# Two hybrid layers: delta rule, convolution, memory attention and stick-breaking attention

A Trainium2 kernel in raw Bass, and a series of changes to it. Each change is traced through the code, then its result is given.

The Sync engine streams weight chunks of 256 rows into a ring of six `raw` slots; the Scalar engine copies each to a rounded high part `whi` and the Vector engine stores the remainder in `wlo`, in rings of seven. The Tensor engine multiplies these with activations split the same way into `xhi` and `xlo`, three products per pair, and accumulates each job in one of two pairs of PSUM banks. The mixers (delta rule, convolution, memory attention, stick-breaking attention) use four more banks, `M`. `make_plan` gives every step a position, each engine but Sync walks the same list and runs the steps it has a function for, and counting semaphores order the engines among one another. At the end of a layer the Vector engine adds the output jobs to the residual in `hid`, which the Sync engine finally stores.

## The inputs

The reference program's inputs, by name, type and shape:

~~~text
x: float32 [1, 256, 2048]
mem: float32 [1, 256, 2048]
mem_norm_g: float32 [2048]
w_mem_kv: float32 [2048, 2048]
mem_k_norm_g: float32 [256]
ev_norm_g: float32 [1, 2048]
ev_w_in: float32 [1, 2048, 9232]
ev_conv_qkv: float32 [1, 4, 3072]
ev_a_log: float32 [1, 8]
ev_dt_bias: float32 [1, 8]
ev_dn_norm_g: float32 [1, 128]
ev_dw_w: float32 [1, 31, 1024]
ev_dw_b: float32 [1, 1024]
ev_ln_g: float32 [1, 1024]
ev_ln_b: float32 [1, 1024]
ev_q_norm_m: float32 [1, 256]
ev_w_out: float32 [1, 3072, 2048]
od_norm_g: float32 [1, 2048]
od_w_in: float32 [1, 2048, 10240]
od_q_norm_c: float32 [1, 128]
od_k_norm_c: float32 [1, 128]
od_q_norm_m: float32 [1, 256]
od_w_out: float32 [1, 3072, 2048]
~~~

## The kernel

This version passes the check below. Parts that the changes do not touch are left out, as marked.

~~~python
import math
import concourse.bass as bass
from concourse import mybir
from contextlib import ExitStack
F32 = mybir.dt.float32
F32R = mybir.dt.float32r
BF16 = mybir.dt.bfloat16
ALU = mybir.AluOpType
ACT = mybir.ActivationFunctionType
AX = mybir.AxisListType
D = 2048
S = 256
T = 2
KT = D // 128
DNW, CVW, MW, SBW = 1024, 1024, 1024, 2048
H_DN, H_MEM, H_SB = 8, 4, 16
EPS = 1e-6
NEG = -1.0e30
CONV, TAPS = 4, 31
Q0, K0, V0, ZA0, BA0 = 0, DNW, 2 * DNW, 3 * DNW, 4 * DNW
GA0 = BA0 + 2 * H_DN
GB0 = GA0 + CVW
# ... lines 23 to 25 left out
JOBS = []
# ... lines 27 to 47 left out
F_OA, F_MEM, F_OB, F_OM, F_H, F_ODD = 16, 24, 40, 48, 56, 72
_jobs()
J_ZB, J_QM, J_ZM, J_OA, J_MEM, J_OB, J_OM, J_ODIN, J_ODOUT = 12, 14, 16, 18, 22, 26, 30, 34, 54
ADDED = [j for j in range(len(JOBS)) if JOBS[j][0] in ("ev_out", "od_out")]
COPIED = [j for j in range(len(JOBS)) if j not in ADDED]
# ... lines 53 to 58 left out
NCH = _n
JOB_OF = [j for j in range(len(JOBS)) for _ in range(JOBS[j][3] // 2)]
LOW, HIGH = list(range(8)), list(range(8, 16))
SLOT = 6 * (LOW + HIGH)
def fills_of(j):
    return range(JOBS[j][4], JOBS[j][4] + JOBS[j][3])
LAST_CHUNK = {}
for _j in range(len(JOBS)):
    for _i, _f in enumerate(fills_of(_j)):
        LAST_CHUNK[_f] = CH0[_j] + _i // 2 + 1
def chunks_before_fill(n):
    before = [m for m in range(n) if SLOT[m] == SLOT[n]]
    return LAST_CHUNK[before[-1]] if before else 0
VEC = [("ev_norm_g", 16), ("mem_norm_g", 16), ("od_norm_g", 16), ("mem_k_norm_g", 2), ("ev_q_norm_m", 2),
       ("od_q_norm_m", 2), ("ev_dn_norm_g", 1), ("od_q_norm_c", 1), ("od_k_norm_c", 1), ("ev_dw_b", 8),
       ("ev_ln_g", 8), ("ev_ln_b", 8)]
VCOL = {}
_n = 0
for _name, _c in VEC:
    VCOL[_name] = _n
    _n += _c
NVEC = _n
V_CONV = 128
V_DW = 256
NV = 512
RAWS, RING, AHEAD = 6, 7, 4
FIRST = 4
DN_STEP = 3.5
CONV_STEP = (1.15, 1.0, 1.35)
PSLOT = dict(zip(range(J_OA), (0, 1, 2, 3, 0, 1, 2, 3, 0, 1, 2, 3, 0, 1, 2, 3, 0, 1)))
PSLOT.update({J_MEM: 0, J_MEM + 1: 1})
PSLOT.update({j: (j - J_ODIN) % 4 for j in range(J_ODIN, J_ODOUT)})
J_Q, J_K, J_V, J_GLU, J_ZA = (0, 6), (1, 7), (2, 8), (3, 9), (5, 11)
def make_plan(last_job):
    placed = []
    def stream(k, pos, items):
        for step, cost in items:
            if step == "at":
                pos = max(pos, cost)
                continue
            if step == "wait":
                pos += cost
                continue
            placed.append((int(pos), k, len(placed), step))
            pos += cost
        return pos
    def after(j):
        return CH0[j + 1] + 3
    def deltanet(g):
        h0 = 4 * g
        s = []
        for h in range(h0, h0 + 4):
            s += [(("dnT", h), .2), (("dnC", h), 1.2), (("dnS", h), .9), (("dnU", h), DN_STEP - 2.1)]
            s += [(("dnB", h - 1), .1)] if h > h0 else []
        s += [("wait", 1), (("dnB", h0 + 3), 1), (("dnV", g), 2), (("dnR", g), 2.2)]
        s += [(("dnG", h), 1) for h in range(h0, h0 + 4)]
        a, b = 2 * g, 2 * g + 1
        s += [("wait", .5), (("d4x", 7 * a), 1)]
        for l in range(7):
            s += [(("d4y", 7 * a + l), 0), (("d4x", 7 * b + l), 1 if l else 1.6)]
            s += [(("d4y", 7 * b + l), 0 if l < 6 else 1)] + ([(("d4x", 7 * a + l + 1), 1)] if l < 6 else [])
        for n in range(11):
            now = [("d5" + "abcde"[n - 2 * q], h0 + q) for q in range(4) if 0 <= n - 2 * q < 5]
            s += [(st, 0) for st in now[:-1]] + [(now[-1], 1)]
        last = [(("d6", g), 1)] + [(("gate", h), .25) for h in range(h0, h0 + 4)]
        return s, last + [("wait", 1)] + [(("d7", h), 2 - 1.2 * g) for h in range(h0, h0 + 4)]
    for c in range(NCH):
        stream(7 if c < 16 else 0, max(-1, c - min(AHEAD, 2 + c // 4)), [(("split", c), 0)])
    stream(0, -1, [(("xt", n), 0) for n in range(2)])
    for n in range(2, KT):
        stream(0, n // 2 - 2, [(("xt", n), 0)])
    stream(0, 4, [(("vec", 0), 0)])
    stream(0, 6, [(("rstd", 0), 0)])
    stream(0, RING + 1, [(("baw", 0), 1), (("ba", 0), 2), (("bat", 0), 4), (("bas", 0), 0)])
    work, last = deltanet(0)
    p = stream(1, after(J_V[0]), work)
    stream(1, p, last)
    work, last = deltanet(1)
    start = max(int(p) + 2, after(J_V[1]))
    p = stream(1, start, work)
    for g in range(2):
# ... lines 140 to 162 left out
    def attend(n0):
# ... lines 164 to 167 left out
        return s
    stream(4, max(p, after(J_MEM + 3) - 2), attend(0))
    for k in range(8):
        stream(5, CH0[J_OA] + k // 2 - 2, [(("mf", F_OA + k), 0)])
        stream(5, CH0[J_OB] + k // 2 - 3, [(("mf", F_OB + k), 0)])
        stream(5, CH0[J_OM] + k // 2 - 1, [(("mf", F_OM + k), 0)])
        stream(5, CH0[J_MEM] + k - 2, [(("xt", F_MEM + 2 * k), 0), (("xt", F_MEM + 2 * k + 1), 0)])
        stream(5, CH0[J_ODOUT] + k // 2 - 2, [(("mf", F_ODD + k), 0)])
        stream(5, CH0[J_ODOUT] + k // 2 + 4, [(("mf", F_ODD + 8 + k), 0)])
        stream(5, CH0[J_ODOUT + 8] + k // 2 - 1, [(("mf", F_ODD + 16 + k), 0)])
    stream(5, CH0[J_MEM] + 6, [(("rstd", 1), 0)])
    for k in range(KT):
        b = k // 4
        stream(5, max(CH0[J_OM + 1 + b] + (1 if b < 3 else 0), CH0[J_ODIN - 1] + (k - 8) // 2 + 1),
               [(("xt", F_H + k), 0)])
    stream(5, CH0[J_ODIN] + 1, [(("rstd", 2), 0)])
    stream(6, CH0[J_ODIN] + 4, [(("sbk", 0), 0)])
    p = 0
    for g in range(4):
        s = [(("sbn", g), 4)] + [(("sbT", h), 1) for h in range(4 * g, 4 * g + 4)]
        s += [("at", after(J_ODIN + 4 * g + 3)), (("tab", g), 0)]
        for h in range(4 * g, 4 * g + 4):
            s += [(("sbz", h), 0), (("zT", 16 + h), 2), (("sbe", h), 1), (("sbc", h), 1), (("sbo", h), 0)]
        p = stream(6, max(p, after(J_ODIN + 4 * g + 1)), s)
    p = stream(6, max(p + 1, after(J_ODIN + 17)), [(("mqs", 2), 1.5), (("mqs", 3), 1.5)]
               + [(("mqT", dt), .5) for dt in range(8, 16)])
    stream(4, after(J_ODIN + 18), [(("zT", n), 1) for n in range(32, 36)])
    stream(4, after(J_ODIN + 19), [(("zT", n), 1) for n in range(36, 40)])
    p = stream(6, max(p, after(J_ODIN + 19)), attend(4))
    for j in range(len(JOBS)):
        late = 5 if j == J_GLU[1] + 1 else 0 if j in (J_ODIN - 1, len(JOBS) - 1) else 1
        stream(-1, CH0[j + 1] + late, [(("evac", j), 0)])
    plan = []
    placed.sort(key=lambda q: q[:3])
    at = 0
    for c in range(NCH):
        while at < len(placed) and placed[at][0] <= c:
            plan.append(placed[at][3])
            at += 1
        plan.append(("chunk", c))
    plan += [q[3] for q in placed[at:]]
    if last_job < len(JOBS):
        stop = plan.index(("evac", last_job - 1)) + 1
        plan = [q for q in plan[:stop] if not (q[0] in ("chunk", "split") and q[1] >= CH0[last_job])
                and not (q[0] == "xt" and q[1] >= F_H)]
    return plan
def prog(nc, x, mem, vecs, w, a_log, dt_bias, out, last_job=len(JOBS)):
# ... lines 215 to 218 left out
    with ctx:
        def sb(name, shape, dt=F32):
            return ctx.enter_context(nc.sbuf_tensor(name, shape, dt))
        def sem(name):
            return ctx.enter_context(nc.semaphore(name))
        raw = sb("raw", [128, RAWS, 2, 512])
        whi = sb("whi", [128, RING, 2, 512], F32R)
        wlo = sb("wlo", [128, RING, 2, 512], F32R)
        xhi = sb("xhi", [128, 16, S], F32R)
        xlo = sb("xlo", [128, 16, S], F32R)
        hid = sb("hid", [128, T, D])
        proj = sb("proj", [128, 4, T, 512])
        reg = sb("reg", [128, 4096])
        cvr = sb("cvr", [128, 10, S])
        mix = sb("mix", [128, 24, S])
        scr = sb("scr", [128, 1024])
        ident = sb("ident", [128, 128])
        ones = sb("ones", [128, 128])
        upto = sb("upto", [128, 128])
        shut = sb("shut", [128, 2, 128], BF16)
        identb = sb("identb", [128, 128], BF16)
        vt = sb("vt", [128, NV])
        qgain = sb("qgain", [128, 1])
        rows = sb("rows", [24, 2, 128])
        ssq = sb("ssq", [128, 3, T])
        rstd = sb("rstd", [128, 3, T])
        mhalf = sb("mhalf", [128, 16])
        ba = sb("ba", [128, T, 2 * H_DN])
        alog = sb("alog", [128, H_DN])
        dtb = sb("dtb", [128, H_DN])
        beta = sb("beta", [128, T, H_DN])
        halfb = sb("halfb", [128, T, H_DN])
# ... lines 251 to 295 left out
        beyond, valid = mflat[:, 21 * S:21 * S + 384], mflat[:, 21 * S + 384:24 * S]
        vrow = pflat[:, 0:512].rearrange("p (a n) -> p a n", a=4)
        wba = reg[:, 0:256].rearrange("p (k n) -> p k n", k=16)
        bar = reg[0:2 * H_DN, 256:512]
        bah = whi[:, RING - 1, 0, 0:256].rearrange("p (k n) -> p k n", k=16)
        bal = wlo[:, RING - 1, 0, 0:256].rearrange("p (k n) -> p k n", k=16)
        def psum(name):
            return ctx.enter_context(nc.psum_tensor(name, [128, 512], F32))
        pj = [[psum(f"job{a}{t}") for t in range(T)] for a in range(2)]
        M = [psum(f"mixer{i}") for i in range(4)]
        s_gain = sem("x_gain_loaded")
        s_vrow = sem("vector_rows_loaded")
        s_small = sem("small_inputs_loaded")
        s_xin = [sem(f"x_columns_loaded{b}") for b in range(4)]
        s_min = sem("mem_loaded")
        s_xre = sem("x_loaded_again")
        s_raw = [sem(f"raw_chunk_loaded{i}") for i in range(RAWS)]
        s_out = sem("output_stored")
        s_hi = sem("chunk_high_parts")
        s_lo = sem("chunk_remainders")
        s_pe = sem("chunks_multiplied")
        s_evA = sem("job_results_copied")
        s_evD = sem("job_results_added")
        s_xp = sem("rows_transposed")
        s_xh = sem("fill_high_parts")
        s_xl = sem("fill_remainders")
        s_const = sem("constants_made")
        s_vp = sem("vectors_transposed")
# ... lines 324 to 438 left out
        def evac_done(j):
            if j in ADDED:
                return s_evD, ADDED.index(j) + 1
            return s_evA, COPIED.index(j) + 1
# ... lines 443 to 457 left out
        def inv_count(i):
            return 7 * (i // 14) + i % 7 + 1
# ... lines 460 to 510 left out
        def gain(name, c):
            return vt[:, VCOL[name] + c:VCOL[name] + c + 1]
        def xt_gain(n):
            return (gain("ev_norm_g", n) if n < F_OA else gain("mem_norm_g", n - F_MEM) if n < F_OB
                    else gain("od_norm_g", n - F_H))
        def turned(n):
            return n + 1 if n < F_OA else n - F_MEM + 17 if n < F_OB else n - F_H + 33
        def mix_tile(n):
            return n - F_OA if n < F_MEM else n - F_OB + 8 if n < F_H else n - F_ODD
# ... lines 520 to 528 left out
        def halves(m, par, l):
            return m[:, par, :, :].rearrange("p m n -> p (m n)").rearrange("p (b c r) -> p b c r", c=2, r=1 << l)
        def dn_source(c):
            return (M[0][:, S:2 * S], M[0][:, 0:S], M[1][:, 0:S])[c]
        def dn_tile(h, c):
            return (8 + h, h, 16 + h)[c]
        mm = nc.tensor.matmul
        act = nc.scalar.activation
        vec = nc.vector
        MQJOB = [J_QM, J_QM + 1, J_ODIN + 16, J_ODIN + 17, J_MEM, J_MEM + 1]
        MQSLOT = [2, 3, 0, 1, 0, 1]
# ... lines 540 to 542 left out
        def _(sp):
            def load_chunk(c):
                j = JOB_OF[c]
                name, r0, c0, _, _ = JOBS[j]
                r = r0 + 256 * (c - CH0[j])
                if c >= RAWS:
                    sp.wait_ge(s_lo, c - RAWS + 1)
                sp.dma_start(raw[:, c % RAWS, :, :], w[name][r:r + 256, c0:c0 + 512].rearrange("(k p) n -> p k n", p=128)
                             ).then_inc(s_raw[c % RAWS], 16)
            sources = vecs(vrow)
            sp.dma_start(sources[0][0], sources[0][1]).then_inc(s_gain, 16)
            for b in range(FIRST):
                sp.dma_start(hid[:, :, 512 * b:512 * b + 512],
                             x[:, 512 * b:512 * b + 512].rearrange("(t p) d -> p t d", p=128)).then_inc(s_xin[b], 16)
                load_chunk(b)
            for dst, src in sources[1:]:
                sp.dma_start(dst, src).then_inc(s_vrow, 16)
            sp.dma_start(wba, w["ev_in"][:, BA0:BA0 + 16].rearrange("(k p) n -> p k n", p=128),
                         allow_slow_non_contiguous=True).then_inc(s_small, 16)
            sp.dma_start(alog[:, :], a_log.partition_broadcast(128)).then_inc(s_small, 16)
            sp.dma_start(dtb[:, :], dt_bias.partition_broadcast(128)).then_inc(s_small, 16)
            for c in range(FIRST, nch):
                load_chunk(c)
            stores = 0
            for b in range(4):
                j = last_job - 4 + b
                sp.wait_ge(*evac_done(j))
                sp.dma_start(out[:, 512 * b:512 * b + 512].rearrange("(t p) d -> p t d", p=128),
                             hid[:, :, 512 * b:512 * b + 512]).then_inc(s_out, 16)
                stores += 16
            sp.wait_ge(s_out, stores)
        @block.gpsimd
        def _(gp):
            own = [0]
            def link(ins):
                own[0] += 1
                ins.then_inc(s_poolq, 1)
                gp.wait_ge(s_poolq, own[0])
            def keep(t, pattern, base, mult, op, fill):
                link(nc.gpsimd.affine_select(out=t, in_=t, compare_op=op, fill=fill, base=base,
                                             pattern=pattern, channel_multiplier=mult))
# ... lines 584 to 603 left out
            def power(out_, in_, n, done):
                nc.gpsimd.tensor_tensor(out_, in_, mhalf[:, 0:n], ALU.pow).then_inc(done, 1)
            def do_rstd(src):
                gp.wait_ge(s_ms, src + 1)
                power(rstd[:, src, :], ssq[:, src, :], T, s_rstd)
            def do_dnB(h):
# ... lines 610 to 634 left out
            def do_d6(g):
                gp.wait_ge(s_oms, g + 1)
                power(oms[:, g, :], oms[:, g, :], 8, s_opw)
            def mq_power(i, n):
                gp.wait_ge(s_mqm, n)
                power(qss[:, i, :], qss[:, i, :], 4, s_mqr)
            def do_sbk(_):
                gp.wait_ge(s_xl, F_H)
                link(nc.gpsimd.memset(mflat[:, 21 * S:24 * S], 1.0))
                keep(beyond[:, 0:128], [[-1, 128]], -1, 1, ALU.is_gt, 0.0)
# ... lines 645 to 662 left out
        def _(sc):
            own = [0]
            def link(ins):
                own[0] += 1
                ins.then_inc(s_actq, 1)
                sc.wait_ge(s_actq, own[0])
            def split(c):
                sc.wait_ge(s_raw[c % RAWS], 16 * (c // RAWS + 1))
                if c >= RING:
                    sc.wait_ge(s_pe, c - RING + 1)
                if c == 2 * RING - 1:
                    sc.wait_ge(s_bap, 1)
                act(whi[:, c % RING, :, :], raw[:, c % RAWS, :, :], ACT.Copy).then_inc(s_hi, 1)
            def do_vec(_):
                sc.wait_ge(s_vp, 2)
# ... lines 678 to 683 left out
            def do_evac(j):
                if j in ADDED:
                    return
                src = 0 if j < J_OA else 1 if j < J_OB else 2
                sc.wait_ge(s_rstd, src + 1)
                sc.wait_ge(s_pe, CH0[j + 1])
                if j in PSLOT:
                    for q in slot_jobs(j):
# ... lines 692 to 694 left out
                for t in range(T):
                    if j in PSLOT:
                        dst = proj[:, PSLOT[j], t, :]
                    else:
                        dst = vm[:, t, 512 * (j - J_MEM - 2):512 * (j - J_MEM - 2) + 512]
                    ins = act(dst, pj[j % 2][t][:, :], ACT.Copy, scale=rstd[:, src, t:t + 1])
                ins.then_inc(evac_done(j)[0], 1)
            def fill_wait(n):
                if chunks_before_fill(n):
                    sc.wait_ge(s_pe, chunks_before_fill(n))
            def do_xt(n):
                sc.wait_ge(s_xp, turned(n))
                fill_wait(n)
                act(xhi[:, SLOT[n], :], M[banks("xt", n)[0]][:, 0:S], ACT.Copy, scale=xt_gain(n)).then_inc(s_xh, 1)
            def do_mf(n):
                sc.wait_ge(*mix_ready(n))
                fill_wait(n)
                act(xhi[:, SLOT[n], :], mix[:, mix_tile(n), :], ACT.Copy).then_inc(s_xh, 1)
            def do_rstd(src):
                if src == 0:
                    for b in range(4):
                        sc.wait_ge(s_xin[b], 16)
                elif src == 1:
                    sc.wait_ge(s_min, 64)
                    sc.wait_ge(s_zp, 16)
                else:
                    sc.wait_ge(*evac_done(J_ODIN - 1))
                    sc.wait_ge(s_scp, 4)
                o = 0 if src == 1 else 2048
                link(act(pflat[:, 0:2048], (memx if src == 1 else hid)[:, 0, :], ACT.Square, accum_out=ssq[:, src, 0:1]))
                ins = act(pflat[:, o:o + 2048], (memx if src == 1 else hid)[:, 1, :], ACT.Square, accum_out=ssq[:, src, 1:2])
                ins.then_inc(s_ss, 1)
            def do_baw(_):
                sc.wait_ge(s_small, 48)
                sc.wait_ge(s_pe, RING)
                act(bah, wba, ACT.Copy).then_inc(s_wbh, 1)
            def do_ba(_):
                sc.wait_ge(s_bap, 1)
                act(bar, M[0][0:16, 0:S], ACT.Copy).then_inc(s_bac, 1)
# ... lines 734 to 748 left out
            def do_za(g):
                sc.wait_ge(*evac_done(J_ZA[g]))
                act(za[:, :, 512 * g:512 * g + 512], proj[:, PSLOT[J_ZA[g]], :, :], ACT.Tanh, scale=0.5).then_inc(s_zat, 1)
# ... lines 752 to 759 left out
            def do_dnS(h):
                sc.wait_ge(s_cv4, 9 * h + 9)
                y = ykqv[:, h % 4, :, :]
                act(M[0][:, :].rearrange("p (c s) -> p c s", c=2), y[:, 0:2, :], ACT.Tanh, scale=0.5)
                act(M[1][:, 0:S], y[:, 2, :], ACT.Tanh, scale=0.5).then_inc(s_th, 1)
# ... lines 765 to 770 left out
            def do_dnV(g):
                sc.wait_ge(s_lnq, 2 * g + 1)
                act(hln[:, g, :, :], hln[:, g, :, :], ACT.Ln).then_inc(s_lnq, 1)
                sc.wait_ge(s_ei, g + 1)
                act(ex[:, g, :, :], ei[:, g, :, :], ACT.Exp).then_inc(s_ex, 1)
# ... lines 776 to 790 left out
            def do_d5a(h):
                sc.wait_ge(s_5ap, h + 1)
                act(dw[h % 2][:, 0, :], M[0][:, 0:128], ACT.Copy).then_inc(s_5a, 1)
# ... lines 794 to 805 left out
            def do_d5d(h):
                sc.wait_ge(s_5dp, h + 1)
                act(dw[h % 2][:, 2, :], M[0][:, 0:128], ACT.Copy).then_inc(s_5d, 1)
# ... lines 809 to 814 left out
            def do_d7(h):
                sc.wait_ge(s_owp, h + 1)
                act(mix[:, h, :], M[2][:, 0:S], ACT.Copy, scale=gain("ev_dn_norm_g", 0)).then_inc(s_mixa, 1)
            def do_glu(i):
                sc.wait_ge(*evac_done(J_GLU[i] + 1))
                b = proj[:, PSLOT[J_GLU[i] + 1], :, :]
                act(b, b, ACT.Tanh, scale=0.5).then_inc(s_glt, 1)
            def do_gT(ct):
                sc.wait_ge(s_gtp, ct + 1)
                act(cvr[:, ct + 2, :], M[3][:, 0:S], ACT.Copy, scale=0.5).then_inc(s_gt, 1)
            def do_lnm(_):
                sc.wait_ge(s_mup, 1)
                sc.wait_ge(s_mqs, 2)
                act(scr[:, 0:S], M[3][:, 0:S], ACT.Copy, scale=1.0 / CVW).then_inc(s_mu, 1)
            def do_lnv(ct):
                sc.wait_ge(s_xc, 1)
                if ct >= 2:
                    sc.wait_ge(s_lvp, ct - 1)
                act(cvr[:, 8 + ct % 2, :], cvr[:, ct, :], ACT.Square).then_inc(s_lsq, 1)
            def do_lnr(_):
                sc.wait_ge(s_var, 1)
                act(scr[:, S:2 * S], scr[:, S:2 * S], ACT.Sqrt).then_inc(s_std, 1)
            def do_lno(ct):
                sc.wait_ge(s_ly, ct + 1)
                if ct >= 2:
                    sc.wait_ge(s_mixb, ct - 1)
                act(cvr[:, 8 + ct % 2, :], cvr[:, ct, :], ACT.Tanh, scale=0.5).then_inc(s_lt, 1)
            def do_zT(n):
                kt = zsource(n)[3]
                sc.wait_ge(s_zp, n + 1)
                if n < 8:
                    sc.wait_ge(s_t[0], 14)
                    sc.wait_ge(s_t[1], 14)
                elif n < 16:
                    sc.wait_ge(s_ow, 16)
                elif n == 16:
                    sc.wait_ge(s_xl, F_OM)
                elif n == 32:
                    sc.wait_ge(s_xl, F_H)
                elif n == 37:
                    sc.wait_ge(s_sbW, 16)
                act(mix[:, kt, :], M[3][:, 0:S], ACT.Copy)
                act(M[3][:, S:2 * S], M[3][:, 0:S], ACT.Tanh, scale=0.5).then_inc(s_zc, 1)
            def squares(i):
                sc.wait_ge(*evac_done(MQJOB[i]))
                if i == 2:
                    sc.wait_ge(s_sbcp, 16)
                if i == 4:
                    sc.wait_ge(s_xn, 1)
                if order[i] > 1:
                    sc.wait_ge(s_mqs, order[i] - 1)
                for t in range(T):
                    for hd in range(2):
                        ins = act(scr[:, 256 * (2 * t + hd):256 * (2 * t + hd) + 256],
                                  proj[:, MQSLOT[i], t, 256 * hd:256 * hd + 256], ACT.Square,
                                  accum_out=qss[:, i, 2 * t + hd:2 * t + hd + 1])
                ins.then_inc(s_mqs, 1)
            def do_mqT(dt):
                sc.wait_ge(s_mqp, dt + 1)
                sc.wait_ge(*((s_mkp, 8) if dt < 8 else (s_sbzp, 16)))
                act(qmt[dt // 8][:, dt % 8, :], M[dt % 2][:, 0:S], ACT.Copy,
                    scale=gain("ev_q_norm_m" if dt < 8 else "od_q_norm_m", dt % 2)).then_inc(s_mqT, 1)
            def do_mkT(dt):
                sc.wait_ge(s_mkp, dt + 1)
                sc.wait_ge(s_ss, 2)
                act(kmt[:, dt, :], M[dt % 2][:, 0:S], ACT.Copy, scale=gain("mem_k_norm_g", dt % 2)).then_inc(s_mkT, 1)
# ... lines 881 to 889 left out
            def do_mat(n):
                sc.wait_ge(s_ptp, n + 1)
                if n:
                    sc.wait_ge(s_maop, 2 * n)
                act(probt, M[1][:, :].rearrange("p (m s) -> p m s", m=2), ACT.Copy).then_inc(s_pt, 1)
            def do_sbn(g):
                for c in range(2):
                    sc.wait_ge(*evac_done(J_ODIN + 4 * g + c))
                    if 2 * g + c:
                        sc.wait_ge(s_sbr, 2 * g + c)
# ... lines 900 to 904 left out
            def do_tab(_):
                sc.preload_act_table_set("natural_log_exp_and_others")
# ... lines 907 to 909 left out
                    sc.wait_ge(s_sbzp, h - 3)
                else:
                    sc.wait_ge(s_mixb, 8)
                act(qk[:, h % 4, 0, :], M[0][:, 0:S], ACT.Copy, scale=qgain[:, 0:1])
                act(qk[:, h % 4, 1, :], M[0][:, S:2 * S], ACT.Copy, scale=gain("od_k_norm_c", 0)).then_inc(s_sbT, 1)
            def do_sbz(h):
                sc.wait_ge(s_sbzp, h + 1)
                sc.wait_ge(s_sbr, 2 * (h // 4) + 2)
                if h:
                    sc.wait_ge(s_sbar, h)
                link(act(absz, M[1][:, 0:384], ACT.Abs))
                link(act(absz, absz, ACT.Exp, scale=-1.0))
                act(absz, absz, ACT.Ln, bias=1.0).then_inc(s_sbA, 1)
            def do_sbe(h):
                sc.wait_ge(s_sbar, h + 1)
                act(spz, spz, ACT.Exp).then_inc(s_sbE, 1)
            def do_mload(b):
                sc.wait_ge(s_5cp, 8)
                sc.wait_ge(s_5dp, 8)
                sc.dma_start(memx[:, :, 512 * b:512 * b + 512],
                             mem[:, 512 * b:512 * b + 512].rearrange("(t p) d -> p t d", p=128)).then_inc(s_min, 16)
            def do_xload(b):
                sc.wait_ge(s_mixa, 8)
                sc.dma_start(hid[:, :, 512 * b:512 * b + 512],
                             x[:, 512 * b:512 * b + 512].rearrange("(t p) d -> p t d", p=128)).then_inc(s_xre, 16)
            steps = {"split": split, "evac": do_evac, "xt": do_xt, "mf": do_mf, "rstd": do_rstd,
                     "baw": do_baw, "ba": do_ba, "bat": do_bat,
                     "za": do_za, "dnC": do_dnC, "dnS": do_dnS, "dnB": do_dnB, "dnV": do_dnV, "dnG": do_dnG, "d4x": do_d4x,
                     "d5a": do_d5a, "d5b": do_d5b, "d5c": do_d5c, "d5d": do_d5d, "d5e": do_d5e, "d7": do_d7,
                     "glu": do_glu, "gT": do_gT, "lnm": do_lnm, "lnv": do_lnv, "lnr": do_lnr, "lno": do_lno,
                     "zT": do_zT, "mqs": squares, "mks": lambda i: squares(4 + i), "mqT": do_mqT, "mkT": do_mkT,
                     "mas": do_mas, "mat": do_mat, "sbn": do_sbn, "tab": do_tab, "sbT": do_sbT, "sbz": do_sbz,
                     "sbe": do_sbe, "mload": do_mload, "xload": do_xload, "vec": do_vec}
            sc.wait_ge(s_vp, 1)
            act(vt[:, 0:16], M[0][:, 0:16], ACT.Copy).then_inc(s_vt, 1)
            sc.wait_ge(s_vt, 1)
            for st, i in plan:
                if st in steps:
                    steps[st](i)
        @block.vector
        def _(ve):
            own = [0]
            def link(ins):
                own[0] += 1
                ins.then_inc(s_dveq, 1)
                ve.wait_ge(s_dveq, own[0])
            def split(c):
                ve.wait_ge(s_hi, c + 1)
                vec.tensor_tensor(wlo[:, c % RING, :, :], raw[:, c % RAWS, :, :], whi[:, c % RING, :, :].bitcast(F32),
                                  ALU.subtract).then_inc(s_lo, 1)
            def do_evac(j):
                if j in COPIED:
                    return
                b = JOBS[j][2] // 512
                ve.wait_ge(s_pe, CH0[j + 1])
                ve.wait_ge(s_xre, 64)
                if evac_done(j)[1] > 1:
# ... lines 967 to 974 left out
            def do_xt(n):
                ve.wait_ge(s_xh, n + 1)
                vec.scalar_tensor_tensor(out=xlo[:, SLOT[n], :], in0=M[banks("xt", n)[0]][:, 0:S], scalar=xt_gain(n),
                                         in1=xhi[:, SLOT[n], :].bitcast(F32), op0=ALU.mult, op1=ALU.subtract
                                         ).then_inc(s_xl, 1)
            def do_mf(n):
                ve.wait_ge(s_xh, n + 1)
                vec.tensor_tensor(xlo[:, SLOT[n], :], mix[:, mix_tile(n), :],
                                  xhi[:, SLOT[n], :].bitcast(F32), ALU.subtract).then_inc(s_xl, 1)
            def do_rstd(src):
                ve.wait_ge(s_ss, src + 1)
                vec.tensor_scalar(ssq[:, src, :], ssq[:, src, :], 1.0 / D, EPS, ALU.mult, ALU.add).then_inc(s_ms, 1)
            def do_baw(_):
                ve.wait_ge(s_wbh, 1)
                vec.tensor_tensor(bal, wba, bah.bitcast(F32), ALU.subtract).then_inc(s_wbl, 1)
            def do_bat(_):
                ve.wait_ge(s_ba, 1)
                ve.wait_ge(s_small, 48)
                vec.tensor_tensor(gu[:, :, :], ba[:, :, H_DN:2 * H_DN],
                                  dtb[:, :].unsqueeze(1).broadcast_to([128, T, H_DN]), ALU.add).then_inc(s_baD, 1)
                ve.wait_ge(s_baA, 1)
                link(vec.tensor_scalar(beta[:, :, :], beta[:, :, :], 0.5, 0.5, ALU.mult, ALU.add))
# ... lines 997 to 1004 left out
            def do_bas(_):
                ve.wait_ge(s_gcp, 1)
                vec.tensor_copy(gcl[:, :, :, :].rearrange("p a t h -> p (a t h)"), M[2][:, 0:32]).then_inc(s_gc, 1)
            def do_za(g):
                ve.wait_ge(s_zat, g + 1)
                v = za[:, :, 512 * g:512 * g + 512]
                vec.scalar_tensor_tensor(out=v, in0=v, scalar=1.0, in1=proj[:, PSLOT[J_ZA[g]], :, :], op0=ALU.add, op1=ALU.mult
                                         ).then_inc(s_za, 1)
# ... lines 1013 to 1031 left out
            def do_dnB(h):
                ve.wait_ge(s_np, h + 1)
                ve.wait_ge(s_tok, h + 1)
                vec.tensor_copy(nrm[:, h, :], M[2][:, 384:388]).then_inc(s_nrm, 1)
# ... lines 1036 to 1047 left out
                def e(a):
                    return ei[:, g, a, :].rearrange("p (h t) -> p h t", h=4)
# ... lines 1050 to 1060 left out
            def do_dnG(h):
                ve.wait_ge(s_eq, h + 1)
                v = aq[:, 2 * (h % 4):2 * (h % 4) + 2, :, :].rearrange("p m c n -> p (m c n)")
                vec.tensor_tensor(v, M[0][:, :], v, ALU.mult).then_inc(s_aq, 1)
# ... lines 1065 to 1090 left out
            def do_d5e(h):
                ve.wait_ge(s_5ep, h + 1)
                vec.tensor_tensor(tok[:, h % 4, 1, :], dw[h % 2][:, 3, :], M[1][:, 0:128], ALU.add).then_inc(s_5e, 1)
# ... lines 1094 to 1133 left out
            def do_lnm(_):
                ve.wait_ge(s_mu, 1)
                v = cvr[:, 0:8, :]
                vec.tensor_tensor(v, v, scr[:, 0:S].unsqueeze(1).broadcast_to([128, 8, S]), ALU.subtract).then_inc(s_xc, 1)
# ... lines 1138 to 1166 left out
            def do_mqs(i):
                mean_squares(i)
                vec.tensor_scalar(qrs[:, i, :], qss[:, i, :], 1.0 / 16, None, ALU.mult).then_inc(s_mqk, 1)
# ... lines 1170 to 1202 left out
            def do_sbz(h):
# ... lines 1204 to 1206 left out
                vec.scalar_tensor_tensor(out=spz, in0=M[1][:, 0:384], scalar=0.0, in1=absz, op0=ALU.max, op1=ALU.add
                                         ).then_inc(s_sbsp, 1)
                ve.wait_ge(s_sbsp, h + 1)
                ve.wait_ge(s_sbk, 1)
                vec.tensor_tensor_scan(absz[:, ::-1], beyond[:, ::-1], spz[:, ::-1], 0.0, ALU.mult, ALU.add
                                       ).then_inc(s_sbcs, 1)
                ve.wait_ge(s_sbcs, h + 1)
                vec.tensor_tensor(spz, M[1][:, 0:384], absz, ALU.subtract).then_inc(s_sbar, 1)
            def do_sbc(h):
                ve.wait_ge(s_sbcp, h + 1)
                if h:
                    ve.wait_ge(s_sbop, h)
                vec.tensor_tensor(wts, M[1][:, 0:384], valid[:, :], ALU.mult).then_inc(s_sbW, 1)
            def do_sbo(h):
                ve.wait_ge(s_sbop, h + 1)
# ... lines 1222 to 1225 left out
            steps = {"split": split, "evac": do_evac, "xt": do_xt, "mf": do_mf, "rstd": do_rstd,
# ... lines 1227 to 1229 left out
                     "d4y": do_d4y, "d5c": do_d5c, "d5e": do_d5e, "d6": do_d6, "gate": do_gate, "glu": do_glu,
                     "conv": do_conv, "lnm": do_lnm, "lnr": do_lnr, "lno": do_lno, "zT": do_zT, "mqs": do_mqs,
                     "mks": do_mks, "mas": do_mas, "mao": do_mao, "sbn": do_sbn, "sbz": do_sbz, "sbc": do_sbc, "sbo": do_sbo}
            ve.wait_ge(s_vt, 1)
            for st, i in plan:
# ... lines 1235 to 1237 left out
        def _(pe):
            def take(st, i):
                for q in bank_free[st, i]:
                    pe.wait_ge(*q)
            def three(out_, k, t, hi, lo, first, last):
                xh, xl = xhi[:, k, 128 * t:128 * t + 128], xlo[:, k, 128 * t:128 * t + 128]
                mm(out_, xh, hi, start=first, stop=False)
                mm(out_, xh, lo, start=False, stop=False)
                return mm(out_, xl, hi, start=False, stop=last)
            def do_chunk(c):
                j = JOB_OF[c]
                kts, fill = JOBS[j][3], JOBS[j][4]
                i = c - CH0[j]
                if i == 0 and j >= 2:
                    pe.wait_ge(*evac_done(j - 2))
                if all(JOBS[q][4] != fill for q in range(j)):
                    pe.wait_ge(s_xl, fill + 2 * i + 2)
                pe.wait_ge(s_lo, c + 1)
                for k in (2 * i, 2 * i + 1):
                    for t in range(T):
                        ins = three(pj[j % 2][t][:, :], SLOT[fill + k], t, whi[:, c % RING, k % 2, :],
                                    wlo[:, c % RING, k % 2, :], k == 0, k == kts - 1)
                ins.then_inc(s_pe, 1)
            def turn(dst, src):
                return nc.tensor.transpose(dst, src, ident[:, :])
            def do_xt(n):
                if n < F_OA:
                    src, k = hid, n
                    pe.wait_ge(s_xin[k // 4], 16)
                elif n < F_OB:
                    src, k = memx, n - F_MEM
                    pe.wait_ge(s_min, 64)
                else:
                    src, k = hid, n - F_H
                    pe.wait_ge(*evac_done(J_OM + k // 4))
                take("xt", n)
                for t in range(T):
                    ins = turn(M[banks("xt", n)[0]][:, 128 * t:128 * t + 128], src[:, t, 128 * k:128 * k + 128])
                ins.then_inc(s_xp, 1)
            def do_vec(_):
                pe.wait_ge(s_vrow, 16 * 14)
                take("vec", 0)
                for a, n in enumerate((NVEC, 96, 128, 120)):
                    ins = nc.tensor.transpose(M[0][:, 128 * a:128 * a + n], vrow[0:n, a, :], ident[0:n, 0:n])
                ins.then_inc(s_vp, 1)
            def do_ba(_):
                pe.wait_ge(s_wbl, 1)
                pe.wait_ge(s_xl, 16)
                take("ba", 0)
                for k in range(KT):
# ... lines 1288 to 1297 left out
            def do_bas(_):
# ... lines 1299 to 1302 left out
                mm(M[2][:, 0:16], upto[:, :], g, start=True, stop=True)
                mm(M[2][:, 16:32], ones[:, :], g, start=True, stop=True).then_inc(s_gcp, 1)
            def do_dnT(h):
                g = h // 4
# ... lines 1307 to 1324 left out
            def do_dnR(g):
                pe.wait_ge(s_ei, g + 1)
                take("dnR", g)
                turn(M[1][0:24, 0:128], ei[:, g, 0:3, :].rearrange("p a m -> p (a m)")).then_inc(s_rp, 1)
# ... lines 1329 to 1370 left out
            def inverse(h, t):
                return tinvt[:, (h % 4) // 2, 2 * (h % 2) + t, :]
            def do_d5a(h):
                pe.wait_ge(s_tks, h + 1)
                pe.wait_ge(s_t[(h % 4) // 2], 7 * (h // 4) + 7)
                take("d5a", h)
                mm(M[0][:, 0:128], inverse(h, 0), tok[:, h % 4, 1, :], start=True, stop=True).then_inc(s_5ap, 1)
            def do_d5b(h):
                pe.wait_ge(s_5a, h + 1)
                take("d5b", h)
                mm(M[1][:, 0:128], tok[:, h % 4, 0, :], dw[h % 2][:, 0, :], start=True, stop=True)
                mm(M[1][:, 128:256], aq[:, 2 * (h % 4), 1, :], dw[h % 2][:, 0, :], start=True, stop=True).then_inc(s_5bp, 1)
            def do_d5c(h):
                pe.wait_ge(s_5b, h + 1)
                take("d5c", h)
                mm(M[2][:, 0:128], ykqv[:, h % 4, 0, 128:256], dw[h % 2][:, 1, :], start=True, stop=True)
                mm(M[2][:, 128:256], ykqv[:, h % 4, 1, 128:256], dw[h % 2][:, 1, :], start=True, stop=True).then_inc(s_5cp, 1)
            def do_d5d(h):
                pe.wait_ge(s_5c, h + 1)
                take("d5d", h)
                mm(M[0][:, 0:128], inverse(h, 1), tok[:, h % 4, 2, :], start=True, stop=True).then_inc(s_5dp, 1)
            def do_d5e(h):
                pe.wait_ge(s_5d, h + 1)
                take("d5e", h)
                mm(M[1][:, 0:128], aq[:, 2 * (h % 4) + 1, 1, :], dw[h % 2][:, 2, :], start=True, stop=True).then_inc(s_5ep, 1)
            def do_d7(h):
                pe.wait_ge(s_ow, 2 * h + 2)
# ... lines 1398 to 1414 left out
            def do_lnv(ct):
                pe.wait_ge(s_lsq, ct + 1)
                take("lnv", ct)
                mm(M[3][:, 0:S], ones[:, :], cvr[:, 8 + ct % 2, :], start=(ct == 0), stop=(ct == 7)).then_inc(s_lvp, 1)
            def do_zT(n):
                j, slot, col, _ = zsource(n)
# ... lines 1421 to 1477 left out
            def do_sbz(h):
# ... lines 1479 to 1481 left out
                mm(M[1][:, 0:128], q[:, 0:128], k[:, 0:128], start=True, stop=True)
                mm(M[1][:, 128:384], q[:, 128:S], k[:, 0:S], start=True, stop=True).then_inc(s_sbzp, 1)
            def do_sbc(h):
                pe.wait_ge(s_sbE, h + 1)
# ... lines 1486 to 1488 left out
            def do_sbo(h):
                pe.wait_ge(s_sbW, h + 1)
                pe.wait_ge(*evac_done(J_ODIN + 4 * (h // 4) + 2))
                take("sbo", h)
                v = proj[:, 2, :, 128 * (h % 4):128 * (h % 4) + 128]
                mm(M[2][:, 0:S], v[:, 0, :], wts[:, 0:256], start=True, stop=False, skip_group_check=True)
                mm(M[2][:, 128:S], v[:, 1, :], wts[:, 256:384], start=False, stop=True, skip_group_check=True
                   ).then_inc(s_sbop, 1)
            steps = {"chunk": do_chunk, "xt": do_xt, "vec": do_vec, "ba": do_ba, "bat": do_bat, "bas": do_bas,
                     "dnT": do_dnT, "dnB": do_dnB, "dnR": do_dnR,
                     "dnG": do_dnG, "d4x": do_d4x, "d4y": do_d4y, "d5a": do_d5a, "d5b": do_d5b, "d5c": do_d5c,
                     "d5d": do_d5d, "d5e": do_d5e, "d7": do_d7, "gT": do_gT, "lnm": do_lnm, "lnv": do_lnv,
                     "zT": do_zT, "mqT": do_mqT, "mkT": do_mkT, "mas": do_mas, "mat": do_mat, "mao": do_mao,
                     "sbT": do_sbT, "sbz": do_sbz, "sbc": do_sbc, "sbo": do_sbo}
            pe.wait_ge(s_const, 1)
            pe.wait_ge(s_gain, 16)
            nc.tensor.transpose(M[0][:, 0:16], vrow[0:16, 0, :], ident[0:16, 0:16]).then_inc(s_vp, 1)
            for st, i in plan:
                if st in steps:
                    steps[st](i)
INS = ["x", "mem", "mem_norm_g", "w_mem_kv", "mem_k_norm_g", "ev_norm_g", "ev_w_in", "ev_conv_qkv", "ev_a_log",
       "ev_dt_bias", "ev_dn_norm_g", "ev_dw_w", "ev_dw_b", "ev_ln_g", "ev_ln_b", "ev_q_norm_m", "ev_w_out",
       "od_norm_g", "od_w_in", "od_q_norm_c", "od_k_norm_c", "od_q_norm_m", "od_w_out"]
LAST = len(JOBS)
def kernel(**inputs):
    import numpy as np
    import concourse.bacc as bacc
    from concourse.bass_utils import run_bass_kernel_spmd
    nc = bacc.Bacc("TRN2", target_bir_lowering=False, num_devices=1)
    arrays, d = {}, {}
    for name in INS:
        a = np.ascontiguousarray(inputs[name])
        arrays[f"in_{name}_dram"] = a
        d[name] = nc.dram_tensor(f"in_{name}_dram", a.shape, mybir.dt.from_np(a.dtype), kind="ExternalInput").ap()
    out = nc.dram_tensor("out_dram", (1, S, D), F32, kind="ExternalOutput").ap()
    def vecs(vrow):
        rows = []
        for name, n in VEC:
            v = d[name]
            v = v[0, :] if len(v.shape) == 2 else v
            rows.append((vrow[VCOL[name]:VCOL[name] + n, 0, :], v.rearrange("(k p) -> k p", p=128)))
        rows.append((vrow[0:96, 1, :], d["ev_conv_qkv"][0, :, :].rearrange("k (c p) -> (k c) p", p=128)))
        dw = d["ev_dw_w"][0, :, :].rearrange("k (c p) -> (k c) p", p=128)
        return rows + [(vrow[0:128, 2, :], dw[0:128, :]), (vrow[0:120, 3, :], dw[128:248, :])]
# ... lines 1533 to 1539 left out
~~~

## The check

Each version is built for the chip and then run in the instruction-level simulator with its race detector on. The run must end, and the outputs must be finite and agree with the reference within bounds. A version can fail by a data race (a PSUM bank conflict among them), a semaphore race, a deadlock, NaN or inf, wrong values, a read of memory that it has not written, or a refusal by the build. The simulator fills memory that was never written with NaN and refuses most reads of bytes that still belong to an earlier tile.

## Change 1, to the kernel above

~~~diff
--- before.py
+++ after.py
@@ -82,7 +82,8 @@
 V_DW = 256
 NV = 512
 RAWS, RING, AHEAD = 6, 7, 4
-FIRST = 4
+X_PIECES = ((0, 256), (256, 512), (512, 1024), (1024, 1536), (1536, 2048))
+WARM = 6
 DN_STEP = 3.5
 CONV_STEP = (1.15, 1.0, 1.35)
 PSLOT = dict(zip(range(J_OA), (0, 1, 2, 3, 0, 1, 2, 3, 0, 1, 2, 3, 0, 1, 2, 3, 0, 1)))
@@ -123,11 +124,11 @@
         last = [(("d6", g), 1)] + [(("gate", h), .25) for h in range(h0, h0 + 4)]
         return s, last + [("wait", 1)] + [(("d7", h), 2 - 1.2 * g) for h in range(h0, h0 + 4)]
     for c in range(NCH):
-        stream(7 if c < 16 else 0, max(-1, c - min(AHEAD, 2 + c // 4)), [(("split", c), 0)])
+        stream(-2 if c == 0 else 7 if c < 16 else 0, max(-1, c - min(AHEAD, 2 + c // 4)), [(("split", c), 0)])
     stream(0, -1, [(("xt", n), 0) for n in range(2)])
     for n in range(2, KT):
         stream(0, n // 2 - 2, [(("xt", n), 0)])
-    stream(0, 4, [(("vec", 0), 0)])
+    stream(0, 6, [(("vec", 0), 0)])
     stream(0, 6, [(("rstd", 0), 0)])
     stream(0, RING + 1, [(("baw", 0), 1), (("ba", 0), 2), (("bat", 0), 4), (("bas", 0), 0)])
     work, last = deltanet(0)
@@ -549,19 +550,7 @@
                     sp.wait_ge(s_lo, c - RAWS + 1)
                 sp.dma_start(raw[:, c % RAWS, :, :], w[name][r:r + 256, c0:c0 + 512].rearrange("(k p) n -> p k n", p=128)
                              ).then_inc(s_raw[c % RAWS], 16)
-            sources = vecs(vrow)
-            sp.dma_start(sources[0][0], sources[0][1]).then_inc(s_gain, 16)
-            for b in range(FIRST):
-                sp.dma_start(hid[:, :, 512 * b:512 * b + 512],
-                             x[:, 512 * b:512 * b + 512].rearrange("(t p) d -> p t d", p=128)).then_inc(s_xin[b], 16)
-                load_chunk(b)
-            for dst, src in sources[1:]:
-                sp.dma_start(dst, src).then_inc(s_vrow, 16)
-            sp.dma_start(wba, w["ev_in"][:, BA0:BA0 + 16].rearrange("(k p) n -> p k n", p=128),
-                         allow_slow_non_contiguous=True).then_inc(s_small, 16)
-            sp.dma_start(alog[:, :], a_log.partition_broadcast(128)).then_inc(s_small, 16)
-            sp.dma_start(dtb[:, :], dt_bias.partition_broadcast(128)).then_inc(s_small, 16)
-            for c in range(FIRST, nch):
+            for c in range(nch):
                 load_chunk(c)
             stores = 0
             for b in range(4):
@@ -713,7 +702,7 @@
             def do_rstd(src):
                 if src == 0:
                     for b in range(4):
-                        sc.wait_ge(s_xin[b], 16)
+                        sc.wait_ge(s_xin[b], 32 if b == 0 else 16)
                 elif src == 1:
                     sc.wait_ge(s_min, 64)
                     sc.wait_ge(s_zp, 16)
@@ -940,6 +929,17 @@
                      "zT": do_zT, "mqs": squares, "mks": lambda i: squares(4 + i), "mqT": do_mqT, "mkT": do_mkT,
                      "mas": do_mas, "mat": do_mat, "sbn": do_sbn, "tab": do_tab, "sbT": do_sbT, "sbz": do_sbz,
                      "sbe": do_sbe, "mload": do_mload, "xload": do_xload, "vec": do_vec}
+            sources = vecs(vrow)
+            sc.dma_start(sources[0][0], sources[0][1]).then_inc(s_gain, 16)
+            for c0, c1 in X_PIECES:
+                sc.dma_start(hid[:, :, c0:c1], x[:, c0:c1].rearrange("(t p) d -> p t d", p=128)
+                             ).then_inc(s_xin[c0 // 512], 16)
+            for dst, src in sources[1:]:
+                sc.dma_start(dst, src).then_inc(s_vrow, 16)
+            sc.dma_start(wba, w["ev_in"][:, BA0:BA0 + 16].rearrange("(k p) n -> p k n", p=128),
+                         allow_slow_non_contiguous=True).then_inc(s_small, 16)
+            sc.dma_start(alog[:, :], a_log.partition_broadcast(128)).then_inc(s_small, 16)
+            sc.dma_start(dtb[:, :], dt_bias.partition_broadcast(128)).then_inc(s_small, 16)
             sc.wait_ge(s_vp, 1)
             act(vt[:, 0:16], M[0][:, 0:16], ACT.Copy).then_inc(s_vt, 1)
             sc.wait_ge(s_vt, 1)
@@ -1244,12 +1244,30 @@
                 mm(out_, xh, hi, start=first, stop=False)
                 mm(out_, xh, lo, start=False, stop=False)
                 return mm(out_, xl, hi, start=False, stop=last)
+            def first_chunk():
+                pe.wait_ge(s_hi, 1)
+                for k in range(2):
+                    pe.wait_ge(s_xh, k + 1)
+                    for t in range(T):
+                        mm(pj[0][t][:, :], xhi[:, SLOT[k], 128 * t:128 * t + 128], whi[:, 0, k, :], start=(k == 0), stop=False)
+                pe.wait_ge(s_lo, 1)
+                for k in range(2):
+                    for t in range(T):
+                        mm(pj[0][t][:, :], xhi[:, SLOT[k], 128 * t:128 * t + 128], wlo[:, 0, k, :], start=False, stop=False)
+                pe.wait_ge(s_xl, 2)
+                for k in range(2):
+                    for t in range(T):
+                        ins = mm(pj[0][t][:, :], xlo[:, SLOT[k], 128 * t:128 * t + 128], whi[:, 0, k, :], start=False, stop=False)
+                ins.then_inc(s_pe, 1)
             def do_chunk(c):
                 j = JOB_OF[c]
                 kts, fill = JOBS[j][3], JOBS[j][4]
                 i = c - CH0[j]
                 if i == 0 and j >= 2:
                     pe.wait_ge(*evac_done(j - 2))
+                if c == 0:
+                    first_chunk()
+                    return
                 if all(JOBS[q][4] != fill for q in range(j)):
                     pe.wait_ge(s_xl, fill + 2 * i + 2)
                 pe.wait_ge(s_lo, c + 1)
@@ -1263,7 +1281,7 @@
             def do_xt(n):
                 if n < F_OA:
                     src, k = hid, n
-                    pe.wait_ge(s_xin[k // 4], 16)
+                    pe.wait_ge(s_xin[k // 4], 32 if k in (2, 3) else 16)
                 elif n < F_OB:
                     src, k = memx, n - F_MEM
                     pe.wait_ge(s_min, 64)
@@ -1503,6 +1521,8 @@
             pe.wait_ge(s_const, 1)
             pe.wait_ge(s_gain, 16)
             nc.tensor.transpose(M[0][:, 0:16], vrow[0:16, 0, :], ident[0:16, 0:16]).then_inc(s_vp, 1)
+            for _ in range(WARM):
+                mm(M[3][:, 0:128], ident[:, :], ident[:, :], start=True, stop=True)
             for st, i in plan:
                 if st in steps:
                     steps[st](i)
~~~

The change moves the small loads and `x`, now in five pieces, to the Scalar queue, reorders chunk 0's matmuls in `first_chunk`, and adds warm-up matmuls. Two things are to be checked: whether `first_chunk` waits for every part of `xhi`, `xlo`, `whi` and `wlo` it reads, and whether `s_xin[0]` at 16 means that columns 0 to 255 of `hid` have landed.

`split(0)` writes slot 0 of `whi` and raises `s_hi` to 1; the Vector engine's `split(0)` writes slot 0 of `wlo` and raises `s_lo` to 1. `do_xt(0)` and `do_xt(1)` fill slots 0 and 1 of `xhi` and `xlo`, one count of `s_xh` and `s_xl` each. `first_chunk` waits for 1, `k + 1`, 1 and 2 ahead of the matching matmuls, so its reads are covered.

`s_xin[c0 // 512]` gives the pieces (0, 256) and (256, 512) the same entry 0. Both DMAs are issued back to back, each adding 16. For `k` 0 and 1 the Tensor engine waits for 16.

The Trainium skill, in "DMA: Bandwidth & Descriptors", says that each of a DMA's up to 16 engines adds 1 when its own share has landed. Eight engines done with both pieces give 8 × 2 = 16 while the other eight have landed nothing, which leaves 64 partitions of columns 0 to 255 unwritten. The wait at 16 can thus be met with the second piece's counts, and `turn` reads `hid` too early: a semaphore race.

Verdict: it fails with a semaphore race.

Result: the version failed with a semaphore race.

~~~text
SemaphoreRace: PE (I-6681) waits for semaphore $103 x_columns_loaded0 >= 16, which can be met by Activation (I-1180) (incremented it to 16) and also by Activation (I-1181) (incremented it to 32): on hardware the wait may pass after either.
~~~

## Change 2, to the kernel above

~~~diff
--- before.py
+++ after.py
@@ -82,7 +82,8 @@
 V_DW = 256
 NV = 512
 RAWS, RING, AHEAD = 6, 7, 4
-FIRST = 4
+X_PIECES = ((0, 256), (256, 512), (512, 1024), (1024, 1536), (1536, 2048))
+WARM = 6
 DN_STEP = 3.5
 CONV_STEP = (1.15, 1.0, 1.35)
 PSLOT = dict(zip(range(J_OA), (0, 1, 2, 3, 0, 1, 2, 3, 0, 1, 2, 3, 0, 1, 2, 3, 0, 1)))
@@ -123,11 +124,11 @@
         last = [(("d6", g), 1)] + [(("gate", h), .25) for h in range(h0, h0 + 4)]
         return s, last + [("wait", 1)] + [(("d7", h), 2 - 1.2 * g) for h in range(h0, h0 + 4)]
     for c in range(NCH):
-        stream(7 if c < 16 else 0, max(-1, c - min(AHEAD, 2 + c // 4)), [(("split", c), 0)])
+        stream(-2 if c == 0 else 7 if c < 16 else 0, max(-1, c - min(AHEAD, 2 + c // 4)), [(("split", c), 0)])
     stream(0, -1, [(("xt", n), 0) for n in range(2)])
     for n in range(2, KT):
         stream(0, n // 2 - 2, [(("xt", n), 0)])
-    stream(0, 4, [(("vec", 0), 0)])
+    stream(0, 6, [(("vec", 0), 0)])
     stream(0, 6, [(("rstd", 0), 0)])
     stream(0, RING + 1, [(("baw", 0), 1), (("ba", 0), 2), (("bat", 0), 4), (("bas", 0), 0)])
     work, last = deltanet(0)
@@ -306,7 +307,7 @@
         s_gain = sem("x_gain_loaded")
         s_vrow = sem("vector_rows_loaded")
         s_small = sem("small_inputs_loaded")
-        s_xin = [sem(f"x_columns_loaded{b}") for b in range(4)]
+        s_xin = [sem(f"x_columns_loaded{b}") for b in range(len(X_PIECES))]
         s_min = sem("mem_loaded")
         s_xre = sem("x_loaded_again")
         s_raw = [sem(f"raw_chunk_loaded{i}") for i in range(RAWS)]
@@ -549,19 +550,7 @@
                     sp.wait_ge(s_lo, c - RAWS + 1)
                 sp.dma_start(raw[:, c % RAWS, :, :], w[name][r:r + 256, c0:c0 + 512].rearrange("(k p) n -> p k n", p=128)
                              ).then_inc(s_raw[c % RAWS], 16)
-            sources = vecs(vrow)
-            sp.dma_start(sources[0][0], sources[0][1]).then_inc(s_gain, 16)
-            for b in range(FIRST):
-                sp.dma_start(hid[:, :, 512 * b:512 * b + 512],
-                             x[:, 512 * b:512 * b + 512].rearrange("(t p) d -> p t d", p=128)).then_inc(s_xin[b], 16)
-                load_chunk(b)
-            for dst, src in sources[1:]:
-                sp.dma_start(dst, src).then_inc(s_vrow, 16)
-            sp.dma_start(wba, w["ev_in"][:, BA0:BA0 + 16].rearrange("(k p) n -> p k n", p=128),
-                         allow_slow_non_contiguous=True).then_inc(s_small, 16)
-            sp.dma_start(alog[:, :], a_log.partition_broadcast(128)).then_inc(s_small, 16)
-            sp.dma_start(dtb[:, :], dt_bias.partition_broadcast(128)).then_inc(s_small, 16)
-            for c in range(FIRST, nch):
+            for c in range(nch):
                 load_chunk(c)
             stores = 0
             for b in range(4):
@@ -712,7 +701,7 @@
                 act(xhi[:, SLOT[n], :], mix[:, mix_tile(n), :], ACT.Copy).then_inc(s_xh, 1)
             def do_rstd(src):
                 if src == 0:
-                    for b in range(4):
+                    for b in range(len(X_PIECES)):
                         sc.wait_ge(s_xin[b], 16)
                 elif src == 1:
                     sc.wait_ge(s_min, 64)
@@ -940,6 +929,16 @@
                      "zT": do_zT, "mqs": squares, "mks": lambda i: squares(4 + i), "mqT": do_mqT, "mkT": do_mkT,
                      "mas": do_mas, "mat": do_mat, "sbn": do_sbn, "tab": do_tab, "sbT": do_sbT, "sbz": do_sbz,
                      "sbe": do_sbe, "mload": do_mload, "xload": do_xload, "vec": do_vec}
+            sources = vecs(vrow)
+            sc.dma_start(sources[0][0], sources[0][1]).then_inc(s_gain, 16)
+            for b, (c0, c1) in enumerate(X_PIECES):
+                sc.dma_start(hid[:, :, c0:c1], x[:, c0:c1].rearrange("(t p) d -> p t d", p=128)).then_inc(s_xin[b], 16)
+            for dst, src in sources[1:]:
+                sc.dma_start(dst, src).then_inc(s_vrow, 16)
+            sc.dma_start(wba, w["ev_in"][:, BA0:BA0 + 16].rearrange("(k p) n -> p k n", p=128),
+                         allow_slow_non_contiguous=True).then_inc(s_small, 16)
+            sc.dma_start(alog[:, :], a_log.partition_broadcast(128)).then_inc(s_small, 16)
+            sc.dma_start(dtb[:, :], dt_bias.partition_broadcast(128)).then_inc(s_small, 16)
             sc.wait_ge(s_vp, 1)
             act(vt[:, 0:16], M[0][:, 0:16], ACT.Copy).then_inc(s_vt, 1)
             sc.wait_ge(s_vt, 1)
@@ -1263,7 +1262,7 @@
             def do_xt(n):
                 if n < F_OA:
                     src, k = hid, n
-                    pe.wait_ge(s_xin[k // 4], 16)
+                    pe.wait_ge(s_xin[k // 2 if k < 4 else k // 4 + 1], 16)
                 elif n < F_OB:
                     src, k = memx, n - F_MEM
                     pe.wait_ge(s_min, 64)
@@ -1503,6 +1502,8 @@
             pe.wait_ge(s_const, 1)
             pe.wait_ge(s_gain, 16)
             nc.tensor.transpose(M[0][:, 0:16], vrow[0:16, 0, :], ident[0:16, 0:16]).then_inc(s_vp, 1)
+            for _ in range(WARM):
+                mm(M[3][:, 0:128], ident[:, :], ident[:, :], start=True, stop=True)
             for st, i in plan:
                 if st in steps:
                     steps[st](i)
~~~

The change moves the small loads and `x`, now in five pieces with one semaphore each, to the Scalar queue, plans `vec` later, and adds warm-up matmuls into `M[3]`. Two things are to be checked: whether each `do_xt` waits on the `s_xin` entry covering its columns of `hid`, and whether `vrow` is fully read before `do_rstd` overwrites `pflat`.

Step `xt` `n` below 16 reads columns 128k to 128k + 127 of `hid`, with `k` equal to `n`. `k // 2 if k < 4 else k // 4 + 1` gives entry 0 for `k` 0 and 1, entry 1 for 2 and 3, then 2, 3 and 4 for each further four. `X_PIECES` has the bounds 0, 256, 512, 1024, 1536 and 2048, so each entry covers its columns. One DMA raises each entry, so 16 means that piece has landed in full; `do_rstd(0)` waits for all five.

`vrow` is `pflat[:, 0:512]`, and `do_rstd(0)` writes `pflat[:, 0:2048]`. Both `vec` and `rstd` stand at position 6 of stream 0, with `vec` placed first. The Tensor engine's `do_vec` waits for `16 * 14`, the full count of 14 loads, and its fourth transpose raises `s_vp` to 2. Matmuls complete in program order, as the Trainium skill states in "TensorE: Matmul & The Clock Gate", so all reads of `vrow` are then over. The Scalar engine's `do_vec` waits for that 2 ahead of its Square.

The warm-up matmuls read only `ident`, after `s_const`, and precede every planned write of `M[3]` on the same engine.

Verdict: it passes the check.

Result: the version passed the check.

## Change 3, on top of change 2

~~~diff
--- before.py
+++ after.py
@@ -1243,12 +1243,30 @@
                 mm(out_, xh, hi, start=first, stop=False)
                 mm(out_, xh, lo, start=False, stop=False)
                 return mm(out_, xl, hi, start=False, stop=last)
+            def first_chunk():
+                pe.wait_ge(s_hi, 1)
+                for k in range(2):
+                    pe.wait_ge(s_xh, k + 1)
+                    for t in range(T):
+                        mm(pj[0][t][:, :], xhi[:, SLOT[k], 128 * t:128 * t + 128], whi[:, 0, k, :], start=(k == 0), stop=False)
+                pe.wait_ge(s_lo, 1)
+                for k in range(2):
+                    for t in range(T):
+                        mm(pj[0][t][:, :], xhi[:, SLOT[k], 128 * t:128 * t + 128], wlo[:, 0, k, :], start=False, stop=False)
+                pe.wait_ge(s_xl, 2)
+                for k in range(2):
+                    for t in range(T):
+                        ins = mm(pj[0][t][:, :], xlo[:, SLOT[k], 128 * t:128 * t + 128], whi[:, 0, k, :], start=False, stop=False)
+                ins.then_inc(s_pe, 1)
             def do_chunk(c):
                 j = JOB_OF[c]
                 kts, fill = JOBS[j][3], JOBS[j][4]
                 i = c - CH0[j]
                 if i == 0 and j >= 2:
                     pe.wait_ge(*evac_done(j - 2))
+                if c == 0:
+                    first_chunk()
+                    return
                 if all(JOBS[q][4] != fill for q in range(j)):
                     pe.wait_ge(s_xl, fill + 2 * i + 2)
                 pe.wait_ge(s_lo, c + 1)
~~~

The change gives chunk 0 its own function, `first_chunk`, which groups its matmuls by operand half and waits for each half separately. Two things are to be checked: whether the waits on `s_hi`, `s_xh`, `s_lo` and `s_xl` cover every tile its matmuls read, and whether each bank of `pj[0]` is started exactly once and accumulates all products of the chunk.

The first loop reads `whi[:, 0, k, :]` and `xhi[:, SLOT[k], ...]`, with slots 0 and 1. `split(0)` writes both halves of `whi` slot 0 and then raises `s_hi` to 1; the Scalar engine's `do_xt(k)` raises `s_xh` to `k + 1`. The second loop adds `wlo`, which the Vector engine's `split(0)` finishes with `s_lo` at 1. The third adds `xlo`, whose slots 0 and 1 are done at `s_xl` 2. Each wait stands ahead of the first matmul that needs it. None of these producers waits for chunk 0: `split` looks at `s_pe` only from `c >= RING`, which is 7.

Each `pj[0][t]` is 512 fp32 wide, one bank of its own. It gets two high-high, two high-remainder and two remainder-high products, the six that `three` issues for `k` 0 and 1. `start=(k == 0)` is true once per bank, at its first matmul, and chunk 1 goes on at `k` 2 with `first` false, so nothing clears the sum.

The last of the twelve matmuls raises `s_pe`. Matmuls complete in program order, so that count releases the slot only after all reads.

Verdict: it passes the check.

Result: the version passed the check.
